# A change to a kernel

A Trainium2 kernel in raw Bass. Each change is traced through the code before it is run; then its result is given, and at the end why.

## The inputs

From the reference program:

~~~python
D_MODEL = 1024
BATCH = 1
SEQ = 256
DEPTH = 1
MEM_LEN = 256
MOBA_HEADS = D_MODEL // 128
MOBA_HEAD_DIM = 64
MOBA_WIDTH = MOBA_HEADS * MOBA_HEAD_DIM
MOBA_BLOCK = 256
MOBA_TOPK = 3
MOBA_Q_CHUNK = 32
GLA_HEADS = 4
GLA_VAL_DIM = (D_MODEL // 2) // GLA_HEADS
GLA_KEY_DIM = GLA_VAL_DIM // 2
GLA_K_WIDTH = GLA_HEADS * GLA_KEY_DIM
GLA_V_WIDTH = GLA_HEADS * GLA_VAL_DIM
GLA_GATE_RANK = 16
GLA_GATE_TEMP = 16.0
GLA_CHUNK = 64
MIX_WIDTH = MOBA_WIDTH + GLA_V_WIDTH
IN_SPLITS = (MOBA_WIDTH, MOBA_WIDTH, MOBA_WIDTH, GLA_K_WIDTH, GLA_K_WIDTH, GLA_V_WIDTH, GLA_V_WIDTH, GLA_GATE_RANK)
IN_WIDTH = 3 * MOBA_WIDTH + 2 * GLA_K_WIDTH + 2 * GLA_V_WIDTH + GLA_GATE_RANK
XATTN_HEADS = 4
XATTN_HEAD_DIM = D_MODEL // XATTN_HEADS
D_FF = 4 * D_MODEL
LN_EPS = 1e-5
RMS_EPS = 1e-6
DEEPNORM_ALPHA = (2.0 * DEPTH) ** 0.25
DEEPNORM_BETA = (8.0 * DEPTH) ** -0.25
kernel_name = "hymba_moba_gla_deepnorm_layer"
_drawn_inputs = setup_inputs
def setup_inputs(seed: int = 0) -> dict:
    key = jax.random.key(seed)
    ks = jax.random.split(key, 32)
    f32 = jnp.float32
    def nrm(k, shape, fan_in, gain=1.0):
        return jax.random.normal(k, shape, f32) * (gain * fan_in ** -0.5)
    L = DEPTH
    b = DEEPNORM_BETA
    in_gains = (1.0, 1.0, b, 1.0, 1.0, b, 1.0, 1.0)
    pieces = [nrm(ks[10 + i], (L, D_MODEL, w), D_MODEL, g) for i, (w, g) in enumerate(zip(IN_SPLITS, in_gains))]
    w_in = jnp.concatenate(pieces, axis=-1)
    xkv = jnp.concatenate([nrm(ks[20], (L, D_MODEL, D_MODEL), D_MODEL), nrm(ks[21], (L, D_MODEL, D_MODEL), D_MODEL, b)], axis=-1)
    return {
        "x": jax.random.normal(ks[0], (BATCH, SEQ, D_MODEL), f32),
        "mem": jax.random.normal(ks[1], (BATCH, MEM_LEN, D_MODEL), f32),
        "w_in": w_in,
        "w_gate_up": nrm(ks[2], (L, GLA_GATE_RANK, GLA_K_WIDTH), GLA_GATE_RANK),
        "b_gate": 0.1 * jax.random.normal(ks[3], (L, GLA_K_WIDTH), f32),
        "gla_norm_g": 1.0 + 0.02 * jax.random.normal(ks[4], (L, GLA_VAL_DIM), f32),
        "w_mix_o": nrm(ks[5], (L, MIX_WIDTH, D_MODEL), MIX_WIDTH, b),
        "ln1_g": 1.0 + 0.02 * jax.random.normal(ks[6], (L, D_MODEL), f32),
        "ln1_b": 0.02 * jax.random.normal(ks[7], (L, D_MODEL), f32),
        "w_xq": nrm(ks[8], (L, D_MODEL, D_MODEL), D_MODEL),
        "w_xkv": xkv,
        "w_xo": nrm(ks[9], (L, D_MODEL, D_MODEL), D_MODEL, b),
        "ln2_g": 1.0 + 0.02 * jax.random.normal(ks[22], (L, D_MODEL), f32),
        "ln2_b": 0.02 * jax.random.normal(ks[23], (L, D_MODEL), f32),
        "w_ff1": nrm(ks[24], (L, D_MODEL, D_FF), D_MODEL, b),
        "w_ff2": nrm(ks[25], (L, D_FF, D_MODEL), D_FF, b),
        "ln3_g": 1.0 + 0.02 * jax.random.normal(ks[26], (L, D_MODEL), f32),
        "ln3_b": 0.02 * jax.random.normal(ks[27], (L, D_MODEL), f32),
    }
def setup_inputs(seed=0):
    import zlib
    import numpy as np
    out = dict(_drawn_inputs(seed))
    spreads = {}
    factors = {'w_gate_up': 2.839,
     'b_gate': 7.089,
     'gla_norm_g': 25.296,
     'ln1_g': 2.716,
     'ln1_b': 2.861,
     'ln2_g': 7.664,
     'ln2_b': 7.863,
     'ln3_g': 7.821,
     'ln3_b': 8.73}
    for name, (base, spread) in spreads.items():
        noise = np.random.default_rng([zlib.crc32(name.encode()), seed]).standard_normal(out[name].shape)
        drawn = base * np.exp(spread * noise) if base else spread * noise
        out[name] = __import__('jax').numpy.asarray(drawn.astype(out[name].dtype))
    for name, factor in factors.items():
        out[name] = (out[name] * factor).astype(out[name].dtype)
    return out
~~~

## The kernel

This version passes the check below. Parts that the changes do not touch are left out, as marked.

~~~python
from contextlib import ExitStack
import numpy as np
import concourse.bass as bass
from concourse import mybir
D = 1024
S = 256
P = 128
HA, DA = 8, 64
HG, DK, DV = 4, 64, 128
CHUNK = 64
RANK = 16
HX, DX = 4, 256
# ... lines 13 to 23 left out
PAIRS = 16
# ... lines 25 to 31 left out
RAW_B = {"B11": 0, "B22": 1, "B21": 2, "B12": 3, "T3": 3}
# ... lines 33 to 37 left out
P_BANK = {"P1": 0, "P2": 3, "P3": 2, "P4": 1, "P5": 4, "P6": 5, "P7": 6}
UP_BANK = [7, 6]
ORDER = ["P1", "P2", "P7", "P3", "P5", "P6", "P4"]
LAST_ORDER = ["P1", "P2", "P6", "P5", "P3", "P7", "P4"]
LAST_S = S_PAIRS[-1]
def s_rank(q):
    return S_PAIRS.index(q)
# ... lines 45 to 91 left out
FF_UNITS = [("down", 0), ("up", 2), ("up", 3), ("down", 1)]
for _q in range(1, PAIRS - 2):
    FF_UNITS += [("up", _q + 3), ("down", _q + 1)]
def ff_unit(kind, n):
    return unit(C_FF1_0, 1) + 1 + FF_UNITS.index((kind, n))
# ... lines 97 to 119 left out
def build(nc, x, lead, memT, w_in, w_glr, w_gate_up, b_gate, gla_norm_g, w_mix_o, ln1_g, ln1_b, w_xq, w_xkv,
# ... lines 121 to 126 left out
    with ctx:
        def sb(name, shape, dt=f32):
            return ctx.enter_context(nc.sbuf_tensor(name, shape, dt))
        def sem(name):
            return ctx.enter_context(nc.semaphore(name))
        raw = sb("raw", [P, RAW, 2048])
        w_hi = sb("w_hi", [P, 2, 2, 2048], f32r)
        w_lo = sb("w_lo", [P, 2, 2, 2048], f32r)
# ... lines 135 to 154 left out
        stats = sb("stats", [P, 3, 2, 2, 6])
        mv = sb("mv", [P, 3, 2, 2])
# ... lines 157 to 163 left out
        with ExitStack() as first:
            const = first.enter_context(nc.sbuf_tensor("const", [P, N_CONST], f32))
            probs = first.enter_context(nc.sbuf_tensor("probs", [P, HA * 384], f32))
            probsT = first.enter_context(nc.sbuf_tensor("probsT", [P, HA * 384], f32))
            qk = first.enter_context(nc.sbuf_tensor("qk", [P, 2048], f32))
            values = first.enter_context(nc.sbuf_tensor("values", [P, 2048], f32))
# ... lines 170 to 217 left out
        hidden = [qk[:, 1024 * b:1024 * (b + 1)] for b in range(2)]
# ... lines 219 to 223 left out
        sums_w = probs[:, 0:2048]
        down_hi = [again[:, at["values"]:at["values"] + 3584], w_hi[:, 0].rearrange("p h n -> p (h n)")[:, 0:3584]]
        down_lo = [again[:, at["values"] + 3584:at["values"] + 7168],
                   w_lo[:, 0].rearrange("p h n -> p (h n)")[:, 0:3584]]
        first_product, first_and_sixth, with_fifth, with_seventh = [sums_w[:, n * 512:(n + 1) * 512] for n in range(4)]
# ... lines 229 to 232 left out
        wglr_thrice = wglr[:].unsqueeze(2).to_broadcast([P, 8, 3, RANK])
        def level_mask(n):
            return const[:, C_MASK + n * P:C_MASK + (n + 1) * P].bitcast(i32)
        bank = [ctx.enter_context(nc.psum_tensor(f"bank{b}", [P, 512], f32)) for b in range(8)]
# ... lines 237 to 251 left out
        dve_link, act_link, pool_link = sem("dve_link"), sem("act_link"), sem("pool_link")
# ... lines 253 to 270 left out
        sq_done = sem("sq_done")
        last_lo = sem("last_lo")
        up_hi, up_lo, up_full, up_free = map(sem, ("up_hi", "up_lo", "up_full", "up_free"))
        down_raw_hi, down_raw_lo = sem("down_raw_hi"), sem("down_raw_lo")
        t3_in = [sem(f"t3_in{r}") for r in range(2)]
        t2_made, t1_t4_made, wsum_hi, wsum_lo = map(sem, ("t2_made", "t1_t4_made", "wsum_hi", "wsum_lo"))
        halves_added, relu_done, hidden_done, asum_made = map(sem, ("halves_added", "relu_done", "hidden_done", "asum_made"))
        a_hi, a_lo = sem("a_hi"), sem("a_lo")
        difference_made = sem("difference_made")
        negative_hi, negative_lo = sem("negative_hi"), sem("negative_lo")
# ... lines 281 to 286 stand in the diff
            return bank[b]
        def freed(name):
            return bank_free[FILL[name][0]]
        def wait_out(eng, name):
            b, before = FILL[name]
            eng.wait_ge(bank_free[b], before + 1)
        def wait_lo(eng, u):
            if u < EARLY:
                eng.wait_ge(early_lo, early_count(EARLY_LEAVES[u], EARLY_ROW))
            elif u in POOL_UNITS:
# ... lines 297 to 313 left out
        def half_view(u):
            return raw[:, u % RAW, :]
        ln3_rows = half_view(ff_unit("up", PAIRS - 1))
        block = ctx.enter_context(nc.Block())
        @block.sync
        def _(sp):
# ... lines 320 to 325 left out
            def load(u, src, tiles):
                if u >= RAW:
                    wait_lo(sp, u - RAW)
                sp.dma_start(half_view(u).rearrange("p (a n) -> p a n", a=tiles), src).then_inc(raw_in[u % RAW], 16)
# ... lines 330 to 362 left out
            for n, (kind, at_pair) in enumerate(FF_UNITS):
# ... lines 364 to 366 left out
                else:
# ... lines 368 to 370 left out
                    else:
                        sp.wait_ge(down_raw_lo, pair + 1)
                        if KINDS[pair] == "S":
                            sp.wait_ge(t1_t4_made, s_rank(pair) + 1)
                if kind == "down":
                    src = w_ff2[at_pair]
                else:
                    src = w_ff1[at_pair] if at_pair < PAIRS else w_ff2[PAIRS - 1]
                sp.dma_start(half_view(u), src).then_inc(raw_in[u % RAW], 16)
            sp.wait_ge(up_lo, PAIRS - 2)
# ... lines 381 to 388 left out
        def _(pool):
# ... lines 390 to 438 left out
            for t in range(2):
                wait_out(pool, f"rg{t}")
                v = sg[:, t, :].rearrange("p (h n) -> p h n", h=HG)
                pool.tensor_tensor(v, v, gnorm[:, :].unsqueeze(1).to_broadcast([P, HG, DV]), ALU.mult)\
                    .then_inc(gate_done, 1)
            def lo_half(u, half):
                cut = slice(half * 1024, (half + 1) * 1024)
                pool.wait_ge(hi_done, hi_count(u))
                pool.tensor_tensor(w_lo[:, 0, 1, cut], half_view(u)[:, cut], w_hi[:, 0, 1, cut].bitcast(f32),
                                   ALU.subtract).then_inc(pool_lo, 1)
# ... lines 449 to 468 left out
            pool.tensor_tensor(actA_lo[sl], yT_half, actA_hi[sl].bitcast(f32), ALU.subtract)\
                .then_inc(yT_lo, 1)
            inverse_root(1, 1, 1)
            for q in S_PAIRS:
                r, u = s_rank(q), ff_unit("down", q)
                pool.wait_ge(raw_in[u % RAW], raw_count(u))
                pool.dma_start(half_view(u)[:, 1536:2048], w_ff2[q, :, 512:1024], accum_op=ALU.add)\
                    .then_inc(t3_in[r % 2], 16)
# ... lines 477 to 479 left out
        def _(act):
            def hi(u, dst, chunk=None):
# ... lines 482 to 488 left out
                act.copy(dst, half_view(u)).then_inc(hi_done, 1)
# ... lines 490 to 505 left out
            for n, k0, k1, a, b in EARLY_CUTS[1:]:
                act.wait_ge(early_in[n], 16)
                act.copy(early_part(actA_hi, w_hi, k0, k1, a, b), early_raw[:, k0:k1, a:b]).then_inc(early_hi, 1)
# ... lines 509 to 512 left out
            act.dma_start(wgu[:], w_gate_up.unsqueeze(0).to_broadcast([6, RANK, 256])).then_inc(wgu_in, 16)
# ... lines 514 to 517 left out
            act.copy(glrT[:], bank[4][0:6 * RANK, 0:S]).then_inc(glr_hi, 1)
# ... lines 519 to 702 left out
            def seed_cross(t):
                act.wait_ge(ln_done, 2 * t + 2)
                for c in range(2):
                    wait_out(act, ("xq11", "xq20", "xq21", "xq30")[2 * t + c])
                    seed(bank[FILL[f"xo{t}{c}"][0]], t, c)
# ... lines 708 to 723 left out
            def up_high(p):
                u = ff_unit("up", p)
# ... lines 726 to 730 left out
                act.copy(w_hi[:, 1, p % 2, :], half_view(u)).then_inc(up_hi, 1)
            def down_high(q):
                u = ff_unit("down", q)
                act.wait_ge(raw_in[u % RAW], raw_count(u))
                if KINDS[q] == "S":
                    act.wait_ge(t3_in[s_rank(q) % 2], 16 * (s_rank(q) // 2 + 1))
                if q == 0:
                    wait_full(act, "cpv3")
                elif q == 1:
                    wait_full(act, "hid1")
                else:
                    act.wait_ge(pair_used, q - 1)
                act.copy(down_hi[q % 2][:, 0:2048], half_view(u)).then_inc(down_raw_hi, 1)
            def wsum_high(q):
                if KINDS[q] != "S":
                    return
                r = s_rank(q)
                act.wait_ge(t1_t4_made, r + 1)
# ... lines 749 to 752 left out
                act.copy(down_hi[q % 2][:, 2048:3584], sums_w[:, 0:1536]).then_inc(wsum_hi, 1)
            def empty(p, m):
                n = 2 * (p - 2) + m
                act.wait_ge(up_full, n + 1)
                if p >= 4:
                    act.wait_ge(relu_done, p - 3)
                act.copy(emptied_by[p % 2][:, m], bank[UP_BANK[n] if n < 2 else 7][:, :]).then_inc(up_free, 1)
            def square(p):
                act.wait_ge(halves_added, p - 1)
                act.wait_ge(a_lo, p - 1)
                v = hidden[p % 2][:, 0:512]
                act.activation(v.rearrange("p (m s) -> p m s", m=2), emptied_by[p % 2][:, :, 0:S], ACT.Relu).then_inc(relu_done, 1)
                act.wait_ge(relu_done, p - 1)
                act.activation(v, v, ACT.Square).then_inc(hidden_done, 1)
            def hidden_high(p):
                if KINDS[p] != "L":
                    act.wait_ge(asum_made, asum_count(p))
                elif p >= 2:
                    act.wait_ge(hidden_done, p - 1)
                if p >= 3:
                    act.wait_ge(pair_used, p - 2)
                first, width = 512 - N_RAW_A[KINDS[p]] * P, N_A[KINDS[p]] * P
                act.copy(blocks[p % 3][:, 0:width], hidden[p % 2][:, first:first + width]).then_inc(a_hi, 1)
            def first_pieces_high():
                wait_out(act, "ht1")
                act.copy(blocks[0][:, 0:512], hidden[0][:, 0:512]).then_inc(first_a_hi, 1)
            def first_negative_high():
                act.wait_ge(first_a_hi, 1)
                act.mul(negative[:, 0], hidden[0][:, 0:512].rearrange("p (m t s) -> p m t s", m=2, t=2)[:, :, 0],
                        -1.0).then_inc(negative_hi, 1)
            def first_differences_high():
                act.wait_ge(asum_made, asum_count(0))
                act.copy(blocks[0][:, 512:768], hidden[0][:, 512:768]).then_inc(a_hi, 1)
            def first_relu(t):
                wait_full(act, f"hid{t}")
                act.activation(emptied[:, t], bank[FILL[f"hid{t}"][0]][:, :], ACT.Relu).then_inc(freed(f"hid{t}"), 1)
            def seed_product(name, src, scale=ALPHA):
                act.mul(bank[P_BANK[name]][:, :], src, scale).then_inc(seeded, 1)
# ... lines 791 to 806 left out
            down_high(0)
# ... lines 808 to 811 left out
            down_high(1)
# ... lines 813 to 816 left out
            first_pieces_high()
            empty(2, 0)
            wait_out(act, "ht0")
            seed_product("P5", X[:, 0, 0:512])
            first_differences_high()
            first_negative_high()
            act.wait_ge(difference_made, 1)
            seed_product("P3", rows_difference)
            empty(2, 1)
            wsum_high(1)
# ... lines 827 to 847 stand in the diff
            square(LAST_S + 1)
            hidden_high(LAST_S + 1)
            act.wait_ge(wsum_lo, len(S_PAIRS))
            act.wait_ge(product_done, 1)
            act.copy(first_product, bank[P_BANK["P1"]][:, :]).then_inc(p1_copied, 1)
            empty(LAST_S + 2, 1)
            square(LAST_S + 2)
            hidden_high(LAST_S + 2)
        @block.vector
        def _(dve):
            chain = [0]
            def link(ins):
                chain[0] += 1
                ins.then_inc(dve_link, 1)
                dve.wait_ge(dve_link, chain[0])
            def lo(u, dst, hi_part):
                dve.wait_ge(hi_done, hi_count(u))
                dve.tensor_tensor(dst, half_view(u), hi_part.bitcast(f32), ALU.subtract).then_inc(lo_done, 1)
            def lo_half(c, half):
                lo(unit(c, half), w_lo[:, c % 2, half, :], w_hi[:, c % 2, half, :])
# ... lines 868 to 870 left out
            for n, (load, k0, k1, a, b) in enumerate(EARLY_CUTS):
# ... lines 872 to 875 left out
                dve.tensor_tensor(early_part(actA_lo, w_lo, k0, k1, a, b), early_raw[:, k0:k1, a:b],
                                  early_part(actA_hi, w_hi, k0, k1, a, b).bitcast(f32), ALU.subtract).then_inc(early_lo, 1)
                if load == WGLR_BEHIND and b == EARLY_ROW:
                    dve.wait_ge(wglr_hi, 1)
                    dve.tensor_tensor(wglr_parts[:, :, 0:3, 1, :], wglr_thrice, wglr_parts[:, :, 0:3, 0, :].bitcast(f32),
                                      ALU.subtract).then_inc(wglr_lo, 1)
# ... lines 882 to 892 left out
            dve.tensor_tensor(glrT[low_rows, :], b[low_rows, 0:S], glrT[low_rows, :].bitcast(f32), ALU.subtract)\
# ... lines 894 to 899 left out
            dve.tensor_tensor(wgu_split[low_rows, :], wgu[low_rows, :], wgu_split[low_rows, :].bitcast(f32), ALU.subtract)\
# ... lines 901 to 907 left out
            for f in range(2):
                i = dve.tensor_scalar(zlin[:, f * S:(f + 1) * S], b[:, f * S:(f + 1) * S], bgate[:, f:f + 1], None, ALU.add)
                i.then_inc(freed("z") if f == 1 else dve_link, 1)
            chain[0] += 1
            dve.wait_ge(dve_link, chain[0])
# ... lines 913 to 916 left out
            link(dve.scalar_tensor_tensor(zlin, zlin, 0.0, zabs, ALU.min, ALU.subtract))
# ... lines 918 to 934 left out
            def norm(h):
                dve.wait_ge(exp_done, 2 * h + 2)
                link(dve.reciprocal(rsums[:, 2 * h:2 * h + 2], sums[:, 2 * h:2 * h + 2]))
# ... lines 938 to 954 left out
            def exponents(n):
# ... lines 956 to 960 left out
                if n < len(LEVELS) and LEVELS[n] < CHUNK:
# ... lines 962 to 964 left out
                    mid = cv[:, :, 0, w - 1:w].to_broadcast([P, 512 // (2 * w), w])
                    link(dve.tensor_tensor(ev[:, :, 0, :], mid, cv[:, :, 0, :], ALU.subtract))
                    dve.tensor_tensor(ev[:, :, 1, :], cv[:, :, 1, :], mid, ALU.subtract).then_inc(expo_done, 1)
# ... lines 968 to 970 left out
                def last(c):
                    return cv[:, :, c, CHUNK - 1:CHUNK].to_broadcast([P, 2, CHUNK])
                if n < len(LEVELS):
                    for c in (0, 2):
                        link(dve.tensor_tensor(ev[:, :, c, :], last(c), cv[:, :, c, :], ALU.subtract))
                    link(dve.tensor_copy(ev[:, :, 1, :], cv[:, :, 1, :]))
                    dve.tensor_copy(ev[:, :, 3, :], cv[:, :, 3, :]).then_inc(expo_done, 1)
                else:
                    link(dve.tensor_tensor(ev[:, :, 0, :], last(0), cv[:, :, 0, :], ALU.subtract))
                    link(dve.tensor_tensor(ev[:, :, 0, :], ev[:, :, 0, :], last(1), ALU.add))
                    link(dve.tensor_tensor(ev[:, :, 1, :], last(1), cv[:, :, 1, :], ALU.subtract))
                    link(dve.tensor_copy(ev[:, :, 2, :], cv[:, :, 2, :]))
                    dve.tensor_tensor(ev[:, :, 3, :], cv[:, :, 3, :], last(2), ALU.add).then_inc(expo_done, 1)
            def masked(n):
# ... lines 985 to 991 left out
                dve.copy_predicated(
                    att[:, 0:1024].rearrange("p (a b c w) -> p a b c w", a=8, c=2, w=w)[:, :, :, 1, :],
                    level_mask(n).rearrange("p (b c w) -> p b c w", c=2, w=w)[:, :, 1, :]
                    .unsqueeze(1).to_broadcast([P, 8, 64 // w, w]),
                    b[:, :].rearrange("p (a b w) -> p a b w", a=8, w=w)).then_inc(freed(name), 1)
            def silu(t):
                dve.wait_ge(expr_done, t + 1)
                v = sg[:, t, :]
                link(dve.tensor_scalar(v, v, 1.0, None, ALU.add))
                link(dve.reciprocal(v, v))
                b = wait_full(dve, f"rg{t}")
                dve.tensor_tensor(v, v, b[:, :], ALU.mult).then_inc(freed(f"rg{t}"), 1)
            def mix(n, name):
# ... lines 1005 to 1009 left out
                dve.tensor_tensor(actA_lo[sl], b[:, :].rearrange("p (m s) -> p m s", m=hi_part.shape[1]),
                                  hi_part.bitcast(f32), ALU.subtract).then_inc(freed(name), 1)
# ... lines 1012 to 1039 left out
            def memk_sum(h):
                wait_out(dve, f"xk{h}1")
                parts = [(0, 1), (1, 2)] if h == 0 else [(0, 2)]
                for a, b in parts:
                    v = memk_halves[h][:, a:b]
                    i = dve.tensor_tensor(memkT[:, 2 * h + a:2 * h + b, :], v[:, :, 0, :], v[:, :, 1, :], ALU.add)
                    if b < 2:
                        link(i)
# ... lines 1048 to 1055 left out
            for t in range(2):
                b = bank[FILL[f"av{t}"][0]]
                for h in range(HG):
# ... lines 1059 to 1061 left out
                    i.then_inc(dve_link if h < HG - 1 else freed(f"av{t}"), 1)
                chain[0] += HG - 1
            for t in range(2):
                dve.wait_ge(ssq_done, 4 * t + 4)
                dve.wait_ge(dve_link, chain[0])
# ... lines 1067 to 1081 left out
            def half_stats(n, t, c, banks):
                b, full, _ = banks[c]
                dve.wait_ge(full[0], full[1])
                dve.bn_stats(stats[:, n, t, c, :], b[:, :]).then_inc(dve_link, 1)
                chain[0] += 1
            def normalize(n, t, banks):
                dve.wait_ge(dve_link, chain[0])
                link(dve.bn_aggr(mv[:, n, t, :], stats[:, n, t, :, :].rearrange("p c k -> p (c k)")))
                dve.tensor_scalar(vareps[:, n, t, :], mv[:, n, t, 1:2], LN_EPS, None, ALU.add).then_inc(var_done, 1)
                dve.wait_ge(ln_in[n], 32)
                cols = [slice(c * 512, (c + 1) * 512) for c in range(2)]
                kept = [X[:, t, c] if n == 0 else b[:, :] for c, (b, _, _) in zip(cols, banks)]
                for v, c, (b, _, free) in zip(kept, cols, banks):
                    dve.scalar_tensor_tensor(v, b[:, :], mv[:, n, t, 0:1], lng[:, c],
                                             ALU.subtract, ALU.mult).then_inc(free, 1)
                dve.wait_ge(rstd_done, 2 * n + t + 1)
                for v, c, (_, full, free) in zip(kept, cols, banks):
# ... lines 1099 to 1101 left out
            def layer_norm(n, t, banks):
                for c in range(2):
                    half_stats(n, t, c, banks)
                normalize(n, t, banks)
            def front_banks(t, name):
                return [(bank[FILL[f"{name}{t}{c}"][0]],
                         (bank_full[FILL[f"{name}{t}{c}"][0]], FILL[f"{name}{t}{c}"][1] + 1),
                         freed(f"{name}{t}{c}")) for c in range(2)]
            def xpose(n, name):
# ... lines 1111 to 1114 left out
                dve.tensor_tensor(actA_lo[sl], b[:, :].rearrange("p (m s) -> p m s", m=4),
                                  actA_hi[sl].bitcast(f32), ALU.subtract).then_inc(freed(name), 1)
# ... lines 1117 to 1124 left out
            def piece(k, name=None):
                src = mem_pieces[k] if name is None else wait_full(dve, name)[:, :]
                dve.wait_ge(mem_hi, k + 1)
                dve.tensor_tensor(mem_lo_pieces[k], src, mem_hi_pieces[k].bitcast(f32), ALU.subtract)\
# ... lines 1129 to 1134 left out
            def cq(h):
                sl = (slice(None), slice(2 * h, 2 * h + 2), slice(None))
                dve.wait_ge(cq_hi_done, h + 1)
                dve.tensor_tensor(cq_lo[sl], cprobs[:, h], cq_hi[sl].bitcast(f32), ALU.subtract)\
                    .then_inc(cq_lo_done, 1)
            def cT(h):
                b = wait_full(dve, f"cpt{h}")
                dve.wait_ge(cT_hi_done, h + 1)
                dve.tensor_tensor(cprobsT_lo[:, h], b[:, :].rearrange("p (m s) -> p m s", m=2),
                                  cprobsT_hi[:, h].bitcast(f32), ALU.subtract).then_inc(freed(f"cpt{h}"), 1)
# ... lines 1145 to 1147 left out
            def cmaxes(h):
                b = wait_full(dve, f"cs{h}")
                link(dve.tensor_reduce(cmax[:, 2 * h:2 * h + 2], b[:, :].rearrange("p (t m) -> p t m", t=2),
# ... lines 1151 to 1153 left out
            def cnorm(h):
                dve.wait_ge(cexp_done, h + 1)
                wait_out(dve, f"cs{h}")
                link(dve.reciprocal(crec[:, 2 * h:2 * h + 2], csum[:, 2 * h:2 * h + 2]))
# ... lines 1158 to 1160 left out
            def cross(h):
                b = wait_full(dve, f"cpv{h}")
                dve.wait_ge(cross_hi, h + 1)
                dve.tensor_tensor(actB_lo[:, 2 * h:2 * h + 2, :], b[:, :].rearrange("p (m s) -> p m s", m=2),
                                  actB_hi[:, 2 * h:2 * h + 2, :].bitcast(f32), ALU.subtract)\
# ... lines 1166 to 1203 left out
            def up_low(p, a=0, b=2048):
                dve.wait_ge(up_hi, p - 1)
                i = dve.tensor_tensor(w_lo[:, 1, p % 2, a:b], half_view(ff_unit("up", p))[:, a:b],
                                      w_hi[:, 1, p % 2, a:b].bitcast(f32), ALU.subtract)
                if b == 2048:
                    i.then_inc(up_lo, 1)
                else:
                    link(i)
            def down_low(q):
                dve.wait_ge(down_raw_hi, q + 1)
                dve.tensor_tensor(down_lo[q % 2][:, 0:2048], half_view(ff_unit("down", q)),
                                  down_hi[q % 2][:, 0:2048].bitcast(f32), ALU.subtract).then_inc(down_raw_lo, 1)
            def weight_sums(q):
                if KINDS[q] != "S":
                    return
                r = s_rank(q)
                u = ff_unit("down", q)
                v = half_view(u)
                b11, t3 = v[:, 0:512], v[:, 1536:2048]
                b22_b21 = v[:, 512:1536].rearrange("p (b n) -> p b n", b=2)
                t2 = sums_w[:, 0:512]
                t1_t4 = sums_w[:, 512:1536].rearrange("p (b n) -> p b n", b=2)
                dve.wait_ge(t3_in[r % 2], 16 * (r // 2 + 1))
                if r == 0:
                    wait_full(dve, "cpv3")
                else:
                    dve.wait_ge(wsum_lo, r)
                dve.tensor_tensor(t2, t3, b11, ALU.subtract).then_inc(t2_made, 1)
# ... lines 1232 to 1237 stand in the diff
                r = s_rank(q)
                dve.wait_ge(wsum_hi, r + 1)
                dve.tensor_tensor(down_lo[q % 2][:, 2048:3584], sums_w[:, 0:1536],
                                  down_hi[q % 2][:, 2048:3584].bitcast(f32), ALU.subtract).then_inc(wsum_lo, 1)
            def add_halves(p):
                dve.wait_ge(up_free, 2 * (p - 2) + 2)
                v = emptied_by[p % 2]
                dve.tensor_tensor(v[:, :, 0:S], v[:, :, 0:S], v[:, :, S:2 * S], ALU.add)\
                    .then_inc(halves_added, 1)
            def hidden_sums(p):
                kind, v = KINDS[p], hidden[p % 2]
                if kind == "L":
                    return
                if p < 2:
                    wait_out(dve, "ht1")
                else:
                    dve.wait_ge(hidden_done, p - 1)
                    dve.wait_ge(a_lo, p - 1)
                by_k = v[:, 0:512].rearrange("p (m t s) -> p m t s", m=2, t=2)
                if kind == "C":
                    dve.tensor_tensor(v[:, 512:768].rearrange("p (m s) -> p m s", m=2), by_k[:, :, 1], by_k[:, :, 0],
                                      ALU.subtract).then_inc(asum_made, 1)
                    return
                a21, a11, a22, a12, s3, s1, s2, s4 = [v[:, n * P:(n + 1) * P] for n in range(8)]
                link(dve.tensor_tensor(v[:, 512:768].rearrange("p (m s) -> p m s", m=2),
                                       a21.unsqueeze(1).to_broadcast([P, 2, P]),
                                       v[:, 128:384].rearrange("p (m s) -> p m s", m=2), ALU.subtract))
                link(dve.tensor_tensor(s2, a11, s1, ALU.subtract))
                dve.tensor_tensor(s4, a12, s2, ALU.subtract).then_inc(asum_made, 1)
            def hidden_low(p):
                first, width = 512 - N_RAW_A[KINDS[p]] * P, N_A[KINDS[p]] * P
                dve.wait_ge(a_hi, p + 1)
                dve.tensor_tensor(blocks[p % 3][:, 896:896 + width], hidden[p % 2][:, first:first + width],
                                  blocks[p % 3][:, 0:width].bitcast(f32), ALU.subtract).then_inc(a_lo, 1)
            lo_half(C_FF1_0, 0)
            def first_pieces_low():
                dve.wait_ge(first_a_hi, 1)
                dve.tensor_tensor(blocks[0][:, 896:1408], hidden[0][:, 0:512], blocks[0][:, 0:512].bitcast(f32),
                                  ALU.subtract).then_inc(first_a_lo, 1)
            def first_negative_low():
                dve.wait_ge(negative_hi, 1)
                dve.scalar_tensor_tensor(negative[:, 1], hidden[0][:, 0:512].rearrange("p (m t s) -> p m t s", m=2, t=2)[:, :, 0],
                                         -1.0, negative[:, 0].bitcast(f32), ALU.mult, ALU.subtract).then_inc(negative_lo, 1)
            def first_differences_low():
                dve.wait_ge(a_hi, 1)
                dve.tensor_tensor(blocks[0][:, 1408:1664], hidden[0][:, 512:768], blocks[0][:, 512:768].bitcast(f32),
                                  ALU.subtract).then_inc(a_lo, 1)
# ... lines 1285 to 1299 left out
            weight_sums(1)
            first_square(1)
            up_low(3)
            wait_full(dve, "cpv3")
            dve.tensor_tensor(rows_difference, X[:, 1, 0:512], X[:, 0, 0:512], ALU.subtract).then_inc(difference_made, 1)
            hidden_sums(0)
            first_pieces_low()
            hidden_sums(1)
            first_differences_low()
            first_negative_low()
            down_low(1)
            add_halves(2)
            hidden_low(1)
# ... lines 1313 to 1320 stand in the diff
                add_halves(q + 2)
            def last_weights_low(c):
                dve.wait_ge(up_hi, PAIRS - 1)
                raw_part, hi_part, lo_part = [v.rearrange("p (m c n) -> p m c n", m=2, c=2)[:, :, c] for v in (
                    half_view(ff_unit("up", PAIRS)), w_hi[:, 1, 0, :], w_lo[:, 1, 0, :])]
                dve.tensor_tensor(lo_part, raw_part, hi_part.bitcast(f32), ALU.subtract).then_inc(last_lo, 1)
            down_low(LAST_S + 1)
            last_weights_low(1)
            hidden_low(LAST_S + 1)
            def product(name):
                dve.wait_ge(product_done, LAST_ORDER.index(name) + 1)
                return bank[P_BANK[name]][:, :]
# ... lines 1333 to 1336 left out
            link(dve.tensor_tensor(first_and_sixth, product("P6"), first_product, ALU.add))
            link(dve.tensor_tensor(with_fifth, product("P5"), first_and_sixth, ALU.add))
            b = product("P3")
            dve.tensor_tensor(b, b, with_fifth, ALU.add).then_inc(corner_done, 1)
            hidden_low(LAST_S + 2)
            last_weights_low(0)
            link(dve.tensor_tensor(with_seventh, product("P7"), first_and_sixth, ALU.add))
            dve.tensor_tensor(bank[P_BANK["P7"]][:, :], product("P5"), with_seventh, ALU.add).then_inc(corner_done, 1)
            b = product("P4")
            dve.tensor_tensor(b, with_seventh, b, ALU.subtract).then_inc(corner_done, 1)
# ... lines 1347 to 1358 stand in the diff
                    dve.scalar_tensor_tensor(banks[c][:, :], banks[c][:, :], mv[:, 2, t, 0:1], ln3_rows[:, c * 512:(c + 1) * 512],
                                             ALU.subtract, ALU.mult).then_inc(corner_mid, 1)
                dve.wait_ge(rstd_done, 4 + before + 1)
                for c in range(2):
                    dve.wait_ge(corner_mid, 2 * before + c + 1)
                    dve.scalar_tensor_tensor(X[:, t, c * 512:(c + 1) * 512], banks[c][:, :], rstd[:, 2, t, :],
                                             ln3_rows[:, D + c * 512:D + (c + 1) * 512], ALU.mult, ALU.add).then_inc(ln_done, 1)
            last_norm(1, ["P3", "P2"], 0)
            last_norm(0, ["P7", "P4"], 1)
        @block.tensor
        def _(pe):
            def begin(name):
# ... lines 1371 to 1373 left out
                return bank[b]
            def full(name):
                return bank_full[FILL[name][0]]
            def three(dst, stat, mov, start, stop, on=False):
                pe.matmul(dst, stat[0], mov[0], start=start, stop=False, skip_group_check=on)
                pe.matmul(dst, stat[0], mov[1], start=False, stop=False, skip_group_check=on)
                return pe.matmul(dst, stat[1], mov[0], start=False, stop=stop, skip_group_check=on)
            def turn(dst, src, first):
                return pe.matmul(dst, src, ident, start=first, stop=True, is_transpose=True, skip_group_check=True)
            def weight(c, k, a, b):
                return [w[:, c % 2, k // 4, (k % 4) * 512 + a:(k % 4) * 512 + b] for w in (w_hi, w_lo)]
            def weight_rows(c, k, a, b):
                return [w[:, c % 2, k // 2, (k % 2) * 1024 + a:(k % 2) * 1024 + b] for w in (w_hi, w_lo)]
            A, B = (actA_hi, actA_lo), (actB_hi, actB_lo)
            def tokens(c, t, src, name, between={}):
                b = begin(name)
                for k in range(8):
# ... lines 1391 to 1394 left out
                    i = three(b[:, :], [a[:, k, t * P:(t + 1) * P] for a in src], weight(c, k, 0, 512), k == 0, k == 7)
                i.then_inc(full(name), 1)
            def rows(c, part, src, names, base, seeds, between={}):
                for t in range(2):
                    for n in range(2):
                        b = bank[FILL[names[2 * t + n]][0]]
                        if part == 0:
                            pe.wait_ge(seeded, seeds + 2 * t + n + 1)
                        for k in range(4):
# ... lines 1404 to 1407 left out
                            i = three(b[:, :], [a[:, base + k, t * P:(t + 1) * P] for a in src],
                                      weight_rows(c, k, n * 512, (n + 1) * 512), False, part == 1 and k == 3, on=True)
# ... lines 1410 to 1414 left out
            for n in WARM_UP:
                pe.matmul(bank[7][:, 0:n], ones[:, 0:P], ones[:, 0:n], start=True, stop=True)
# ... lines 1417 to 1425 left out
            banks = [begin(name) for name in first_names]
# ... lines 1427 to 1436 left out
            for m in range(4):
                if m % 2 == 0:
                    pe.wait_ge(early_hi, early_count(1, EARLY_ROW if m else S + 256) - 1)
                pe.matmul(banks[m][:, 0:S], weight(0, 0, m * P, (m + 1) * P)[0], actA_hi[:, 0, :],
                          start=True, stop=False, skip_group_check=True)
            pe.wait_ge(early_lo, early_count(1, S))
            for m in range(4):
                pe.matmul(banks[m][:, S:2 * S], weight(0, 0, m * P, (m + 1) * P)[0], actA_lo[:, 0, :],
                          start=False, stop=False, skip_group_check=True)
            for k in range(8):
                if k >= 6:
                    low_rank(4 * k - 24)
                if k > 0:
                    pe.wait_ge(early_lo, early_count(k + 1 if k < 6 else 8, S))
                    pe.wait_ge(early_hi, early_count(k + 1, EARLY_ROW) - 1)
                    for m in range(4):
                        high(0, banks[m], k, m)
                pe.wait_ge(early_lo, early_count(k + 1, EARLY_ROW))
                for m in range(4):
                    i = low(0, banks[m], k, m)
# ... lines 1457 to 1459 left out
            banks = []
            def queries(half):
                wait_hi(unit(1, half))
                for k in range(4 * half, 4 * half + 4):
                    for m in range(4):
                        if k == 0:
                            banks.append(begin(qa[m]))
                        high(1, banks[m], k, m)
                wait_lo(pe, unit(1, half))
                for k in range(4 * half, 4 * half + 4):
                    for m in range(4):
                        i = low(1, banks[m], k, m)
# ... lines 1472 to 1481 left out
            def two_blocks(c, m, names, act=actA, ready=None):
# ... lines 1483 to 1490 left out
                for n, name in enumerate(names):
                    for k in range(8):
                        if m + n == 0 and k % 4 == 0:
                            wait_lo(pe, unit(c, k // 4))
                        i = low(c, bank[FILL[name][0]], k, m + n, act)
# ... lines 1496 to 1554 left out
            def off():
                pe.wait_ge(lev_done, 3 * len(LEVELS) + 2)
                banks = [begin("off0"), begin("off1")]
# ... lines 1558 to 1587 left out
            tokens(8, 0, B, "xv00")
            level(6)
            off()
            tokens(8, 1, B, "xv01")
# ... lines 1592 to 1622 left out
            tokens(11, 0, B, "xv10")
            transpose_x(0, 0, "xt")
            tokens(11, 1, B, "xv11", between={4: lambda: transpose_x(0, 1, "xt")})
            def keys(h):
                return [v.rearrange("p (m s) -> p m s", m=2) for v in (mem_hi_pieces[h], mem_lo_pieces[h])]
            def cscore(h):
                b = begin(f"cs{h}")
                pe.wait_ge(cq_lo_done, h + 1)
                for t in range(2):
                    for d in range(2):
                        i = three(b[:, t * S:(t + 1) * S],
# ... lines 1634 to 1643 left out
            def cvalues(h):
                b = begin(f"cpv{h}")
                wait_out(pe, f"cpt{h}")
                for d in range(2):
                    for m in range(2):
                        k, at = 4 + 2 * (h // 2) + m, h % 2 * DX + d * P
                        i = three(b[:, d * S:(d + 1) * S],
# ... lines 1651 to 1676 left out
            rows(14, 0, B, xo, 0, 4, between={
# ... lines 1678 to 1681 left out
            rows(15, 1, B, xo, 4, 4, between={(3, 2): lambda: transpose_x(1, 0, "yt", [0]), (3, 3): lambda: transpose_x(1, 0, "yt", [1])})
# ... lines 1683 to 1692 left out
            def up_block(p, m, between=None):
                n = 2 * (p - 2) + m
                b = bank[UP_BANK[n] if n < 2 else 7]
# ... lines 1696 to 1699 left out
                hi, lo = (v[:, 1, p % 2, :].rearrange("p (k n) -> p k n", k=8) for v in (w_hi, w_lo))
# ... lines 1701 to 1713 left out
            def operands(q, a, b, kind):
# ... lines 1715 to 1719 left out
                else:
                    pe.wait_ge(a_lo, q + 1)
                if b in RAW_B:
                    pe.wait_ge(down_raw_lo, q + 1)
                    at_b = RAW_B[b]
                else:
                    pe.wait_ge(wsum_lo, s_rank(q) + 1)
                    at_b = SUM_B[b]
                cut_a, cut_b = slice(at * P, (at + 1) * P), slice(at_b * 512, (at_b + 1) * 512)
                if a.startswith("-"):
                    return [negative[:, r, at] for r in range(2)], [v[q % 2][:, cut_b] for v in (down_hi, down_lo)]
                return ([blocks[q % 3][:, cut_a], blocks[q % 3][:, 896:1792][:, cut_a]],
                        [v[q % 2][:, cut_b] for v in (down_hi, down_lo)])
            def multiply(q, names):
                first = q == S_PAIRS[0]
                for name in names:
                    a, b = S_PRODUCTS[name]
                    stat, mov = operands(q, a, b, "S")
# ... lines 1738 to 1742 left out
                    i = three(bank[P_BANK[name]][:, :], stat, mov, fresh, False, on=True)
# ... lines 1744 to 1747 left out
            def multiply_plain(q, part):
                for n, (name, a, b) in enumerate(C_PRODUCTS[4 * part:4 * part + 4]):
                    stat, mov = operands(q, a, b, "C")
                    if q == 0 and n % 2 == 0:
                        pe.wait_ge(seeded, 8 + ["P4", "P2", "P5", "P3"].index(name) + 1)
                    i = three(bank[P_BANK[name]][:, :], stat, mov, False, False, on=True)
# ... lines 1754 to 1760 left out
            for q in range(1, LAST_S + 1):
                order, cut = (ORDER, 4) if q < LAST_S else (LAST_ORDER, 2)
                up_block(q + 2, 0)
                multiply(q, order[:cut])
                up_block(q + 2, 1)
                multiply(q, order[cut:])
            def corner(n, q):
                name, t, c = [("P2", 1, 1), ("P3", 1, 0), ("P7", 0, 0), ("P4", 0, 1)][n]
                pe.wait_ge(corner_done, n + 1)
                pe.wait_ge(a_lo, q + 1)
                if q == PAIRS - 1:
                    pe.wait_ge(last_lo, 2 - c)
# ... lines 1773 to 1789 stand in the diff
def kernel(**inputs):
    import concourse.bacc as bacc
    from concourse.bass_utils import run_bass_kernel_spmd
    names = ["x", "lead", "memT", "w_in", "w_glr", "w_gate_up", "b_gate", "gla_norm_g", "w_mix_o", "ln1_g", "ln1_b",
             "w_xq", "w_xkv", "w_xo", "ln2_g", "ln2_b", "w_ff1", "w_ff2", "ln3_g", "ln3_b"]
    laid = {n: np.asarray(a)[0] for n, a in inputs.items()}
    laid["b_gate"] = laid["b_gate"].reshape(2, P).T
    laid["memT"] = laid["mem"].T
    lead = np.concatenate([laid["x"].T, laid["w_in"][:, QG:QG + 512]], axis=1)
# ... lines 1799 to 1802 left out
    rest = w1[:, 512:].reshape(8, P, PAIRS - 2, 256).transpose(2, 1, 0, 3).reshape(PAIRS - 2, P, 2048)
    laid["w_ff1"] = np.concatenate([first, rest], axis=0)
    down = w2.reshape(PAIRS, 2, P, 2, 512).transpose(0, 2, 1, 3, 4)
    pieces = np.stack([down[:, :, 0, 1], down[:, :, 1, 0], down[:, :, 1, 1], down[:, :, 0, 0]], axis=2)
    pieces[PAIRS - 1] = down[PAIRS - 1].reshape(P, 4, 512)
    laid["w_ff2"] = pieces.reshape(PAIRS, P, 2048)
# ... lines 1809 to 1817 left out
~~~

## The check

Each version is built for the chip and then run in the instruction-level simulator with its race detector on. The run must end, and the outputs must be finite and agree with the reference within bounds. A version can fail by a data race, a semaphore race, a deadlock, NaN or inf, wrong values, a read of memory that it has not written, or a refusal by the build. The simulator fills memory that was never written with NaN and refuses most reads of bytes that still belong to an earlier tile.

## Change 1, to the kernel above

~~~diff
--- before.py
+++ after.py
@@ -281,6 +281,7 @@
         first_a_hi, first_a_lo = sem("first_a_hi"), sem("first_a_lo")
         pair_used, product_done, p1_copied, corner_done = map(sem, ("pair_used", "product_done", "p1_copied", "corner_done"))
         corner_full, corner_mid = sem("corner_full"), sem("corner_mid")
+        s3_s1_made, s2_made = sem("s3_s1_made"), sem("s2_made")
         def wait_full(eng, name):
             b, before = FILL[name]
             eng.wait_ge(bank_full[b], before + 1)
@@ -827,21 +828,12 @@
             hidden_high(1)
             for q in range(1, LAST_S):
                 up_high(q + 3)
-                if q < 3:
-                    square(q + 1)
-                    down_high(q + 1)
-                    empty(q + 2, 0)
-                else:
-                    empty(q + 2, 0)
-                    square(q + 1)
-                    down_high(q + 1)
+                square(q + 1)
+                empty(q + 2, 0)
+                down_high(q + 1)
                 wsum_high(q + 1)
-                if q < 7:
-                    hidden_high(q + 1)
-                    empty(q + 2, 1)
-                else:
-                    empty(q + 2, 1)
-                    hidden_high(q + 1)
+                hidden_high(q + 1)
+                empty(q + 2, 1)
             down_high(LAST_S + 1)
             empty(LAST_S + 2, 0)
             up_high(PAIRS)
@@ -1232,6 +1224,26 @@
                 dve.wait_ge(t2_made, r + 1)
                 dve.tensor_tensor(t1_t4, t2.unsqueeze(1).to_broadcast([P, 2, 512]), b22_b21, ALU.subtract)\
                     .then_inc(t1_t4_made, 1)
+            def interleaved_sums(q):
+                r, v, w = s_rank(q), hidden[q % 2], half_view(ff_unit("down", q))
+                a21, a11, a22, a12, s3, s1, s2, s4 = [v[:, n * P:(n + 1) * P] for n in range(8)]
+                t2 = sums_w[:, 0:512]
+                dve.wait_ge(hidden_done, q - 1)
+                dve.wait_ge(a_lo, q - 1)
+                dve.tensor_tensor(v[:, 512:768].rearrange("p (m s) -> p m s", m=2),
+                                  a21.unsqueeze(1).to_broadcast([P, 2, P]),
+                                  v[:, 128:384].rearrange("p (m s) -> p m s", m=2), ALU.subtract).then_inc(s3_s1_made, 1)
+                dve.wait_ge(t3_in[r % 2], 16 * (r // 2 + 1))
+                dve.wait_ge(wsum_lo, r)
+                dve.tensor_tensor(t2, w[:, 1536:2048], w[:, 0:512], ALU.subtract).then_inc(t2_made, 1)
+                dve.wait_ge(s3_s1_made, q - 1)
+                dve.tensor_tensor(s2, a11, s1, ALU.subtract).then_inc(s2_made, 1)
+                dve.wait_ge(t2_made, r + 1)
+                dve.tensor_tensor(sums_w[:, 512:1536].rearrange("p (b n) -> p b n", b=2),
+                                  t2.unsqueeze(1).to_broadcast([P, 2, 512]),
+                                  w[:, 512:1536].rearrange("p (b n) -> p b n", b=2), ALU.subtract).then_inc(t1_t4_made, 1)
+                dve.wait_ge(s2_made, q - 1)
+                dve.tensor_tensor(s4, a12, s2, ALU.subtract).then_inc(asum_made, 1)
             def wsum_low(q):
                 if KINDS[q] != "S":
                     return
@@ -1313,8 +1325,7 @@
             wsum_low(1)
             for q in range(1, LAST_S):
                 up_low(q + 3)
-                weight_sums(q + 1)
-                hidden_sums(q + 1)
+                interleaved_sums(q + 1)
                 down_low(q + 1)
                 hidden_low(q + 1)
                 wsum_low(q + 1)
@@ -1347,12 +1358,20 @@
             def last_norm(t, names, before):
                 order = {"P2": 1, "P3": 2, "P7": 3, "P4": 4}
                 banks = [bank[P_BANK[name]] for name in names]
-                for c in sorted(range(2), key=lambda c: order[names[c]]):
-                    dve.wait_ge(corner_full, order[names[c]])
-                    dve.bn_stats(stats[:, 2, t, c, :], banks[c][:, :]).then_inc(dve_link, 1)
-                    chain[0] += 1
+                if t == 1:
+                    for c in sorted(range(2), key=lambda c: order[names[c]]):
+                        dve.wait_ge(corner_full, order[names[c]])
+                        dve.bn_stats(stats[:, 2, t, c, :], banks[c][:, :]).then_inc(dve_link, 1)
+                        chain[0] += 1
+                    groups = stats[:, 2, t, :, :].rearrange("p c k -> p (c k)")
+                else:
+                    groups = stats[:, 2, :, :, :].rearrange("p t c k -> p (t c k)")
+                    for n in range(4):
+                        dve.wait_ge(corner_full, max(3, n + 2))
+                        dve.bn_stats(groups[:, 6 * n:6 * n + 6], banks[n // 2][:, n % 2 * 256:n % 2 * 256 + 256]).then_inc(dve_link, 1)
+                        chain[0] += 1
                 dve.wait_ge(dve_link, chain[0])
-                link(dve.bn_aggr(mv[:, 2, t, :], stats[:, 2, t, :, :].rearrange("p c k -> p (c k)")))
+                link(dve.bn_aggr(mv[:, 2, t, :], groups))
                 dve.tensor_scalar(vareps[:, 2, t, :], mv[:, 2, t, 1:2], LN_EPS, None, ALU.add).then_inc(var_done, 1)
                 dve.wait_ge(ln_in[2], 32)
                 for c in range(2):
@@ -1773,17 +1792,19 @@
                 else:
                     pe.wait_ge(down_raw_lo, q + 1)
                 a = blocks[q % 3]
-                for m in range(2):
-                    block_at = (2 * m + t) * P
+                parts = [(0, 256), (256, 512)] if (n, q) == (3, PAIRS - 1) else [(0, 512)]
+                for x, y in parts:
+                    for m in range(2):
+                        block_at = (2 * m + t) * P
+                        if q == PAIRS - 1:
+                            mov = [v[:, 1, 0, m * 1024 + c * 512 + x:m * 1024 + c * 512 + y] for v in (w_hi, w_lo)]
+                        else:
+                            b = 512 * RAW_B[f"B{m + 1}{2 - c}"]
+                            mov = [v[q % 2][:, b:b + 512] for v in (down_hi, down_lo)]
+                        i = three(bank[P_BANK[name]][:, x:y], [a[:, at0 + block_at:at0 + block_at + P] for at0 in (0, 896)],
+                                  mov, False, q == PAIRS - 1 and m == 1, on=True)
                     if q == PAIRS - 1:
-                        mov = [v[:, 1, 0, m * 1024 + c * 512:m * 1024 + (c + 1) * 512] for v in (w_hi, w_lo)]
-                    else:
-                        b = 512 * RAW_B[f"B{m + 1}{2 - c}"]
-                        mov = [v[q % 2][:, b:b + 512] for v in (down_hi, down_lo)]
-                    i = three(bank[P_BANK[name]][:, :], [a[:, at0 + block_at:at0 + block_at + P] for at0 in (0, 896)],
-                              mov, False, q == PAIRS - 1 and m == 1, on=True)
-                if q == PAIRS - 1:
-                    i.then_inc(corner_full, 1)
+                        i.then_inc(corner_full, 1)
             for n, q in [(0, PAIRS - 2), (1, PAIRS - 2), (0, PAIRS - 1), (1, PAIRS - 1), (2, PAIRS - 2),
                          (3, PAIRS - 2), (2, PAIRS - 1), (3, PAIRS - 1)]:
                 corner(n, q)
~~~

### Trace

1. The diff, hunk by hunk.
- Hunk 1: two new semaphores, `s3_s1_made` and `s2_made`.
- Hunk 2: ScalarE loop order becomes `up_high`, `square`, `empty(.,0)`, `down_high`, `wsum_high`, `hidden_high`, `empty(.,1)` for every q. It touches bank 7, `emptied_by`, `hidden` and `down_hi`.
- Hunk 3: `interleaved_sums(q)` merges the weight sums (`sums_w`, `half_view`) and the hidden sums (`s3, s1, s2, s4`).
- Hunk 4: the VectorE loop calls it in place of `weight_sums` and `hidden_sums`.
- Hunk 5: `last_norm` for t = 0 takes four `bn_stats` of 256 columns over banks P7 and P4, written to all 24 values of `stats[:, 2]`. It waits on `corner_full` at new counts.
- Hunk 6: `corner(3, 15)` is split into columns 0:256 and 256:512 of bank P4, each with its own `corner_full` increment.

2. Semaphore count. Two more are added against the 256 on the core, of which some are reserved. The total cannot be formed, because many `sem` lines are left out.

3. New counters in `interleaved_sums`. The call runs with q = 2 .. LAST_S.
- At q = 2, `s3_s1_made` becomes 1 and the wait is `q - 1` = 1. At q = 7 it is 6 against 6. At the last trip both are LAST_S − 1.
- `s2_made` counts the same way. Neither semaphore has another incrementer.
- So `s1` is complete before `s2 = a11 - s1`, and `s2` is complete before `s4 = a12 - s2`. These waits replace the two `link` calls. `chain[0]` and `dve_link` lose the same two counts per trip and stay equal.

4. Waits carried over from the removed calls.
- `hidden_sums` had `hidden_done >= p - 1` and `a_lo >= p - 1`. Both are kept.
- `weight_sums` had `t3_in[r % 2]`, `wsum_lo >= r` and `t2_made >= r + 1`. All three are kept.
- Is the `r == 0` branch with `cpv3` lost? `weight_sums(1)` still runs before the loop, and `first = q == S_PAIRS[0]` with the PE loop starting at q = 1 fits rank 0 at pair 1. So r = 1 at q = 2, `t2_made` goes from 1 to 2, and the wait is 2.
- `KINDS` is left out. `multiply` calls `s_rank` for the pairs up to LAST_S, so these are S pairs.

5. Does the new order form a cycle? The VectorE now needs `hidden_done` before it makes `t1_t4`.
- ScalarE trip q: `square(q+1)` needs `halves_added >= q` and `a_lo >= q`. These come from `add_halves(q+1)` and `hidden_low(q-1)` or earlier.
- `add_halves(q+1)` ends VectorE trip q − 1 and needs `empty(q+1, 1)`, which ends ScalarE trip q − 1.
- `wsum_high(q+1)` needs `t1_t4_made` from `interleaved_sums(q+1)`. That needs `square(q+1)`, which is earlier on the same queue.
- `empty(q+2, 0)` needs `up_block(q+2, 0)` and `relu_done >= q - 1`, already met. `down_high(q+1)` needs `pair_used >= q`. The increment line is left out.
- The second `multiply(q, ...)` call follows `up_block(q+2, 1)`, which reuses bank 7 after `empty(q+2, 0)`. That copy now precedes `down_high` on every trip, as in the old order for q ≥ 3.
- `empty(q+2, 1)` after `hidden_high(q+1)` was the order for q < 7. `hidden_high` needs `asum_made` and `pair_used >= q - 1`, and neither depends on that copy.
- The printed waits contain no cycle.

6. Buffer hazards of the reorder. `square(p)` overwrites `hidden[p % 2]` after `a_lo >= p - 1`, which marks the end of `hidden_low(p-2)`. `empty(p, m)` overwrites `emptied_by[p % 2]` after `relu_done >= p - 3`, the Relu of pair p − 2. These waits travel with their functions, so the order among the functions does not remove them.

7. `corner_full` counts. The PE order gives these increments:
- (0,15) gives 1 for P2.
- (1,15) gives 2 for P3.
- (2,15) gives 3 for P7.
- (3,15) gives 4 for columns 0:256 of P4 and 5 for columns 256:512.

For t = 0, `names` is `["P7", "P4"]` and the waits `max(3, n + 2)` are 3, 3, 4, 5. n = 0 and 1 read the halves of P7, n = 2 reads `P4[:, 0:256]`, and n = 3 reads `P4[:, 256:512]`. Each read's own columns are complete at its count, and count 5 is reached. All increments come from matmuls, which the Trainium skill, PSUM — Partial Sum Buffer, says complete in program order.

8. Accumulation in the split. All six matmuls per part have `start=False`, and the written-bits are set per column by earlier products in P4. `mov` for c = 1 takes columns 512:768 and 1536:1792 for the first part, and 768:1024 and 1792:2048 for the second. These are 256 wide and match `bank[:, x:y]`. The sums are unchanged.

9. `stats` reuse. The t = 0 call writes groups 0:24, which cover `stats[:, 2, 1]`, read by the `bn_aggr` of t = 1. That read sits inside `link(...)`, so it is complete first. The new `bn_aggr` waits for `dve_link` after four increments. All four groups are written and have equal size, so the mean and variance over 1024 values hold. The Trainium skill does not say whether a 24-value input has a limit.

10. Is bank P4 touched by two engines at once?
- `P_BANK["P4"]` is bank 1.
- At n = 2, `dve.wait_ge(corner_full, 4)` releases `bn_stats` on `bank1[:, 0:256]`, all 128 partitions.
- Count 4 comes from the last matmul of part (0, 256). The PE goes straight on to six matmuls into `bank1[:, 256:512]`. Its waits (`corner_done`, `a_lo`, `last_lo`) all stand above `for x, y in parts`, and none stands between the parts.
- The VectorE read at n = 2 waits for no later PE increment, and the PE writes wait for nothing from that read.
- The same PSUM page states that a TensorE write and a VectorE read on one bank and quadrant collide even on disjoint columns, and that PSUM must be guarded by bank and quadrant, not by address.
- Both accesses cover all four quadrants of bank 1, with no order either way. This is a bank conflict.

11. The other reads of hunk 5. At n = 0 and 1 the VectorE reads bank 6 (P7) while the PE writes bank 1, which is a different bank. At n = 3 the wait for 5 follows the last PE write.

12. Weighing. Steps 3 to 9 and 11 close on printed waits, with the semaphore total and the wider `bn_aggr` left as small build risks. Step 10 does not close. The pair is unordered on every schedule, so the finding does not depend on timing, although a detector that tracks bytes alone would see disjoint columns. It is met at the end of the run, and no earlier fault was found. The forecast is failure by a PSUM bank conflict between `bn_stats` on `bank1[:, 0:256]` and the matmuls into `bank1[:, 256:512]`.

Verdict before the run: it fails with a data race (chance of passing: 17 in 100).

### Result

The version failed with a data race.

~~~text
PsumBankConflict: PSUM bank conflict (core 0): DVE READ(bank1) and the earlier PE WRITE(bank1) both use PSUM bank 1, partitions 0-31, and nothing orders them: the earlier instruction is PE instruction #2016 and engine DVE is only synchronized with PE instructions through #2010.
Prior Instruction I-4634 :  PE Matmult out=[dt.float32@bank1_set+256:[[512, 128], [1, 256]]] in=[dt.float32r@w_hi_set+5888:[[8192, 128], [1, 256]], dt.float32r@actB_set+1152:[[4096, 128], [1, 128]]] start_tensor_calc=False stop_tensor_calc=True tile_size=(128, 128) tile_position=(0, 0)  update:S[corner_full]++1
Current Instruction I-2059 : DVE BNStats wait:S[corner_full]>=4 out=[dt.float32@stats_set+60:[[72, 128], [1, 6]]] in=[dt.float32@bank1_set:[[512, 128], [1, 256]]]  update:S[dve_link]++1
~~~

## Trying a fix

Step 10 found it: the `BNStats` at `stats_set+60` is n = 2, whose `corner_full>=4` orders it behind PE only through #2010. #2016, writing `bank1_set+256`, raises count 5. Both P4 reads need count 5; the P7 reads in bank 6 may keep 3.

~~~diff
--- before.py
+++ after.py
@@ -1368,5 +1368,5 @@
                     groups = stats[:, 2, :, :, :].rearrange("p t c k -> p (t c k)")
                     for n in range(4):
-                        dve.wait_ge(corner_full, max(3, n + 2))
+                        dve.wait_ge(corner_full, 3 if n < 2 else 5)
                         dve.bn_stats(groups[:, 6 * n:6 * n + 6], banks[n // 2][:, n % 2 * 256:n % 2 * 256 + 256]).then_inc(dve_link, 1)
                         chain[0] += 1
~~~

The last `corner(3, 15)` matmul raises `corner_full` to 5, so both bank 1 reads follow every PE write there, and no PE write waits for those reads. The count is reached and no cycle appears. The four equal groups and the interleaved sums stay. The remaining risk is a fault that this message hid, such as the 24-value `bn_aggr` or a later wait on left-out lines; the loops before the corner already ran. Chance of passing: 91 in 100.

The patched version passed the check.

The pass confirms that the order between bank 1's last matmul and the n = 2 read was all that was missing in the simulator; the patched version was not run on a chip. The patch cures the fault. It gives up the overlap of that read with the matmuls into columns 256:512, so count 4 has no printed waiter and the PE split serves no read. Joining `parts` again, with P4's waits at 4, would also mend it.

## Why change 1 failed

The rule comes from the Trainium skill, PSUM — Partial Sum Buffer: two engines on one bank and quadrant collide even on disjoint columns. Before the change the last increment of `corner_full` sat on the last matmul into P4, and one whole-bank `bn_stats` waited for it. On a chip, whenever the two overlap, that page gives a collision error with status 1004, and colliding reads mostly return wrong data (not run).

The trace in hindsight. The forecast was right. Step 10 decided it, on the counts of step 7. Steps 4 and 5 rested on left-out lines (`KINDS`, `S_PAIRS`, the `pair_used` increment). The patched version keeps every hunk and alters one wait, so the new semaphores, `interleaved_sums`, the ScalarE order and the split sums of steps 2 to 9 hold together in the simulator, though no run tested one of them alone. Its pass also shows that the build accepts the semaphore total and the 24-value `bn_aggr` of step 9, and that the outputs stay within bounds.

To carry over. When a matmul group is split by columns so that a reader can start early, check whether the parts share a PSUM bank and quadrant. If they do, a VectorE or ScalarE access must be ordered against every PE write into that bank and quadrant, not only against those into its own columns: for example, it waits for an increment on the last such write before it, and the first such write after it waits for the access.
